# A change to a kernel

A Trainium2 kernel in raw Bass. Each change is traced through the code before it is run; then its result is given, and at the end why.

## The inputs

From the reference program:

~~~python
D_MODEL = 1024
BATCH = 1
SEQ = 256
DEPTH = 4
CHUNK = 64
N_MIXERS = 3
ALPHA = (2.0 * DEPTH) ** 0.25
BETA = (8.0 * DEPTH) ** -0.25
LN_EPS = 1e-5
RMS_EPS = 1e-5
N_SSD_LAYERS = (DEPTH + 2) // 3
N_SWA_LAYERS = (DEPTH + 1) // 3
N_CA_LAYERS = DEPTH // 3
SSD_D_INNER = 2 * D_MODEL
SSD_HEAD_DIM = 64
SSD_N_HEADS = SSD_D_INNER // SSD_HEAD_DIM
SSD_N_GROUPS = 4
SSD_HEADS_PER_GROUP = SSD_N_HEADS // SSD_N_GROUPS
SSD_D_STATE = 128
SSD_CONV = 4
SSD_CONV_DIM = SSD_D_INNER + 2 * SSD_N_GROUPS * SSD_D_STATE
SSD_IN_DIM = SSD_D_INNER + SSD_CONV_DIM + SSD_N_HEADS
SWA_N_HEADS = 16
SWA_N_KV_HEADS = 4
SWA_HEAD_DIM = D_MODEL // SWA_N_HEADS
SWA_GROUP = SWA_N_HEADS // SWA_N_KV_HEADS
SWA_WINDOW = 128
SWA_BAND_CHUNKS = SWA_WINDOW // CHUNK
SWA_IN_DIM = (SWA_N_HEADS + 2 * SWA_N_KV_HEADS) * SWA_HEAD_DIM
CA_N_HEADS = 16
CA_HEAD_DIM = D_MODEL // CA_N_HEADS
CA_PREV_CHUNKS = 8
CA_BAND = (CA_PREV_CHUNKS + 1) * CHUNK
CA_REL_CLIP = 128
MOE_N_EXPERTS = 16
~~~

The reference program's inputs, by name, type and shape:

~~~text
x: float32 [1, 256, 1024]
ssd_w_in: float32 [2, 1024, 5152]
ssd_conv_w: float32 [2, 4, 3072]
ssd_conv_b: float32 [2, 3072]
ssd_dt_bias: float32 [2, 32]
ssd_a_log: float32 [2, 32]
ssd_d_skip: float32 [2, 32]
ssd_norm_w: float32 [2, 2048]
ssd_w_out: float32 [2, 2048, 1024]
swa_w_in: float32 [1, 1024, 1536]
swa_sinks: float32 [1, 16]
swa_w_out: float32 [1, 1024, 1024]
ca_w_in: float32 [1, 1024, 3072]
ca_rel_bias: float32 [1, 16, 192]
ca_w_out: float32 [1, 1024, 1024]
router_w: float32 [1024, 16]
router_bias: float32 [16]
moe_w_gate: float32 [4, 16, 1024, 256]
moe_w_up: float32 [4, 16, 1024, 256]
moe_w_down: float32 [4, 16, 256, 1024]
ln_mix_g: float32 [4, 1024]
ln_mix_b: float32 [4, 1024]
ln_ffn_g: float32 [4, 1024]
ln_ffn_b: float32 [4, 1024]
~~~

## The kernel

This version passes the check below. Parts that the changes do not touch are left out, as marked.

~~~python
from contextlib import ExitStack
import concourse.bass as bass
from concourse import mybir
F32 = mybir.dt.float32
BF16 = mybir.dt.bfloat16
F32R = mybir.dt.float32r
I32 = mybir.dt.int32
ALU = mybir.AluOpType
ACT = mybir.ActivationFunctionType
AX = mybir.AxisListType
P = 128
D = 1024
T = 256
TT = T // P
KT = D // P
DEPTH = 4
CH = 64
ALPHA = (2.0 * DEPTH) ** 0.25
# ... lines 19 to 25 stand in the diff
CT_X = DI // P
CT_BC = XBC // P
CONV = 4
AH = 16
DH = 64
KVH = 4
REL_CLIP = 128
N_REL = CH - 1 + REL_CLIP + 1
NEG = -1.0e30
NE = 16
FF = D // 4
# ... lines 37 to 42 stand in the diff
PEEL = 2
CAP = CH
# ... lines 45 to 51 stand in the diff
N_IN = {SSD: (DI + XBC) // 256, SWA: 6, CA: 12}
N_OUT = {SSD: 8, SWA: 4, CA: 4}
UNIT0 = []
PROJ0 = []
_u = _p = 0
for _k in KINDS:
    UNIT0.append(_u)
    PROJ0.append(_p)
    _u += N_IN[_k] + N_OUT[_k]
    _p += N_IN[_k]
N_UNITS = _u
def trunk(nc, a, out):
    ctx = ExitStack()
    with ctx:
        def sb(name, shape, dt=F32):
            return ctx.enter_context(nc.sbuf_tensor(name, shape, dt))
        def sem(name):
            return ctx.enter_context(nc.semaphore(name))
        ring = sb("ring", [P, RING, UW])
        x = sb("x", [P, TT, D])
        ln_gb = sb("ln_gb", [P, 2, D])
# ... lines 73 to 77 left out
        d_rows = sb("d_rows", [CT_X, 2, 2])
# ... lines 79 to 87 left out
        rs = sb("rs", [P, TT])
        iota_c = sb("iota_c", [P, 2 * CAP])
        ident_r = sb("ident_r", [P, P], F32R)
        pick = sb("pick", [2 * NH, NH], F32R)
        ones_r = sb("ones_r", [P, P], F32R)
        triu_r = sb("triu_r", [P, P], F32R)
# ... lines 94 to 102 stand in the diff
            return moe_ctx.enter_context(nc.sbuf_tensor(name, shape, dt))
        slot_tok = mb("slot_tok", [P, NE, T], BF16)
        x_hi = mb("x_hi", [P, TT, D], F32R)
        x_lo = mb("x_lo", [P, TT, D], F32R)
        w_hi = [mb(f"{n}_hi", [P, UW], F32R) for n in ("gate", "up")]
        w_lo = [mb(f"{n}_lo", [P, UW], F32R) for n in ("gate", "up")]
# ... lines 109 to 123 left out
        y_hi = mb("y_hi", [P, 2, D], F32R)
        y_lo = mb("y_lo", [P, 2, D], F32R)
        moe_ctx.close()
        top = [0]
        def take(n, reset=None):
# ... lines 129 to 131 left out
            assert top[0] <= ARENA
# ... lines 133 to 136 left out
        sz = take(CT_X * T).rearrange("p (c t) -> p c t", t=T)
        xdt = take(TT * DI).rearrange("p (a c) -> p a c", a=TT)
        cbm = take(NG * SC).rearrange("p (g c) -> p g c", g=NG)
        seg = take(HB * SC).rearrange("p (g c) -> p g c", g=HB)
        dec = take(HB * SC).rearrange("p (g c) -> p g c", g=HB)
        mm_ = take(HB * SC).rearrange("p (g c) -> p g c", g=HB)
        dts = take(8 * TT * NH).rearrange("p (n c) -> p n c", n=8)
        par_rows = xdt[:, 0, 0:4 * P].rearrange("p (j n c) -> p j n c", j=2, n=2)
        gsum = take(NG * T, 0).rearrange("p (g t) -> p g t", g=NG)
# ... lines 146 to 150 left out
        v = take(TT * D).rearrange("p (a c) -> p a c", a=TT)
        oT = take(8 * T).rearrange("p (c t) -> p c t", t=T)
# ... lines 153 to 156 left out
        revx = take(384)
        rel = take(N_REL)
        ps = [ctx.enter_context(nc.psum_tensor(f"ps{i}", [P, 512], F32)) for i in range(8)]
        rev_dram = nc.dram_tensor("rev_dram", (AH, CH, 384), F32, kind="Internal").ap()
        loaded = [sem(f"loaded{s}") for s in range(RING)]
# ... lines 162 to 168 stand in the diff
            "dt_ps", "dt_abs", "dt_exp", "dt_u", "dt_ln", "dt_sb", "cum_ps", "cum_sb", "conv_acc", "conv_done",
            "cb_ps", "cb_sb", "xs_ps", "xdt_sb", "bc_ps", "seg_sb", "dec_sb", "m_sb", "y_ps", "y2_sb", "sq_sb",
            "ss_ps", "ss_sb", "ss_root", "yn_sb",
            "bias_sb", "rel_in", "rev_sb", "rev_out", "bias_in0", "bias_in1", "s_ps", "max_sb", "exp_sb", "p_sb", "pt_ps", "pt_sb", "o_ps", "o_sb",
            "rt_ps", "rt_exp", "gates_sb", "store", "pool_step")}
# ... lines 174 to 176 left out
            return par[:, j, 96 + t:97 + t]
        def par_cb(j, tile):
            return par[:, j, 96 + 32 + tile:97 + 32 + tile]
        def par_nw(j, t):
            return par[:, j, 96 + 64 + t:97 + 64 + t]
# ... lines 182 to 194 stand in the diff
        def landed(u):
            return sum(slot(n) == slot(u) for n in range(u + 1))
        def landed_moe(gw, o, e, n):
            return (gw * NE + o) * (16 * UPE // RING) + 16 * ((e * UPE + n) // RING + 1)
        def down_half(t, half):
            return t.rearrange("p (f n) -> p f n", f=FT)[:, :, half * 512:half * 512 + 512]
        lo_sems = (("gate_lo", 2), ("up_lo", 2), ("down_lo", 2))
        block = ctx.enter_context(nc.Block())
        @block.sync
        def _(sp):
            def put(u, src, g):
                L = max(n for n in range(DEPTH) if UNIT0[n] <= u)
                n = u - UNIT0[L]
# ... lines 208 to 212 left out
                dst = ring[:, slot(u), :].rearrange("p (a b) -> p a b", a=src.shape[1])
                if u == 1:
                    sp.wait_ge(S["x_in"], 16)
                sp.dma_start(dst, src).then_inc(loaded[slot(u)], 16)
# ... lines 217 to 231 left out
            for L in range(DEPTH):
                kind = KINDS[L]
                u = UNIT0[L]
                if kind == SSD:
                    j = occ[L]
                    for n, (what, i) in enumerate(order):
# ... lines 238 to 240 left out
                elif kind == SWA:
                    for n in range(N_IN[SWA]):
                        put(u + n, w_in_unit(a["swa_w_in"][0], 256 * n), g)
                    wo = a["swa_w_out"][0]
                else:
                    for n in range(N_IN[CA]):
                        put(u + n, w_in_unit(a["ca_w_in"][0], 256 * n), g)
                    wo = a["ca_w_out"][0]
                u += N_IN[kind]
                for n in range(N_OUT[kind]):
# ... lines 251 to 256 left out
                last = UNIT0[L] + N_IN[kind] + N_OUT[kind]
                views = (gate_v, up_v, down_v)
                def expert(gw, o, e, n):
                    k = e * UPE + n
                    if k < RING:
                        sp.wait_ge(*used(max(u for u in range(last - RING, last) if slot(u) == k)))
                    name, per = lo_sems[n]
                    sp.wait_ge(S[name], (gw * NE + o + (E0 + e - RING // UPE + 1)) * per)
                    dst = ring[:, k % RING, :]
# ... lines 266 to 285 left out
                sp.wait_ge(S["nwin_sb"], L + 1)
# ... lines 287 to 295 left out
        def _(pe):
            def unit_wait(u):
                pe.wait_ge(loaded[slot(u)], 16 * landed(u))
            def unit(u, r):
                return ring[:, slot(u), :].rearrange("p (a b) -> p a b", a=r)
            def turn_x(n):
# ... lines 302 to 306 left out
                for kp in range(4):
                    for k in (2 * kp, 2 * kp + 1):
                        for tt in range(TT):
                            c = (k % 2) * T + tt * P
                            t = pe.transpose(ps[kp][:, c:c + P], x[:, tt, k:D:KT], ident[:])
                    t.then_inc(S["xt_ps"], 1)
            def project_in(u, pg):
                unit_wait(u)
                if pg >= 4:
                    pe.wait_ge(S["proj_free"], pg - 3)
                w = unit(u, KT)
                for c in range(2):
                    for k in range(KT):
# ... lines 320 to 338 stand in the diff
                pe.wait_ge(S["par_rows_d"], 2)
                for j in range(2):
                    pe.transpose(ps[7][:, 176 * j:176 * j + 96], par_rows[0:96, j, 0, :], ident[0:96, 0:96])
                    t = pe.transpose(ps[7][:, 176 * j + 96:176 * j + 176], par_rows[0:80, j, 1, :], ident[0:80, 0:80])
                t.then_inc(S["par_ps"], 1)
# ... lines 344 to 346 left out
            def xt_wait(n):
                pe.wait_ge(S["xt_sb"], 4 * (n + 1))
            def ssd(L):
                j = occ[L]
                pg0 = PROJ0[L]
                u0 = UNIT0[L]
# ... lines 353 to 361 left out
                for n in range(4):
                    project_in(u0 + n, pg0 + n).then_inc(S["proj_ready"], 1)
# ... lines 364 to 373 left out
                for n in range(4, 12):
                    project_in(u0 + n, pg0 + n).then_inc(S["proj_ready"], 1)
                pe.wait_ge(S["conv_done"], j * CT_BC + 8)
                pe.wait_ge(S["cum_sb"], 2 * (j + 1))
                for g in range(NG):
                    bt, c_t = cv[:, CT_X + g, :], cv[:, CT_X + NG + g, :]
# ... lines 380 to 382 left out
                for n in range(12, 20):
                    project_in(u0 + n, pg0 + n).then_inc(S["proj_ready"], 1)
                pe.wait_ge(S["conv_done"], j * CT_BC + 24)
                for q in range(8):
                    tt, c4 = q % 2, q // 2
                    if q < 4:
                        pe.wait_ge(S["cb_sb"], NG * j + q + 1)
# ... lines 390 to 394 left out
                def bc(h):
                    if h == 0:
                        pe.wait_ge(S["proj_free"], pg0 + 20)
# ... lines 398 to 401 left out
                def yh(h):
# ... lines 403 to 405 left out
                    if h % 4 == 0 and h >= 16:
                        pe.wait_ge(S["y2_sb"], j * CT_X + 2 * (h // 4 - 3))
# ... lines 408 to 411 left out
                    pe.matmul(o[:, c:c + T], xdt[:, 0, h * DH:h * DH + DH], mm_[:, h % HB, 0:T], start=True, stop=False)
                    t = pe.matmul(o[:, c + P:c + T], xdt[:, 1, h * DH:h * DH + DH], mm_[:, h % HB, T:SC],
                                  start=False, stop=True)
                    t.then_inc(S["y_ps"], 1)
                def sumsq(g):
                    if g >= 1:
                        pe.wait_ge(S["ss_sb"], j * NG + g)
                    for c in range(4):
                        pe.wait_ge(S["sq_sb"], j * CT_X + 4 * g + c + 1)
# ... lines 421 to 428 left out
                    yh(h)
                    if h % 8 == 4 and h >= 8:
                        sumsq(h // 8 - 1)
                def ready(ct):
                    if ct == 0:
# ... lines 434 to 441 stand in the diff
                pg0, u0 = PROJ0[L], UNIT0[L]
                xt_wait(2 * L)
                nqk = 5 if kind == SWA else 8
                for n in range(nqk):
                    project_in(u0 + n, pg0 + n).then_inc(S["proj_ready"], 1)
                for n in range(nqk, N_IN[kind]):
                    pg = pg0 + n
                    unit_wait(u0 + n)
                    pe.wait_ge(S["proj_free"], pg - 3)
                    w = unit(u0 + n, KT)
# ... lines 452 to 455 left out
                    t.then_inc(S["proj_ready"], 1)
                pe.wait_ge(S["proj_free"], pg0 + N_IN[kind])
# ... lines 458 to 488 left out
                scores(0)
                scores(1)
                for h in range(AH):
                    turn_p(h)
                    if h + 2 < AH:
# ... lines 494 to 500 stand in the diff
                    for k in range(KT):
                        t = pe.matmul(ps[4][:, tt * NE:tt * NE + NE], xT[:, k, tt * P:tt * P + P], w_rt[:, k, :],
                                      start=k == 0, stop=k == KT - 1)
                t.then_inc(S["rt_ps"], 1)
                if L == 0:
                    pe.wait_ge(S["zeroed"], 6)
# ... lines 507 to 511 left out
                pe.matmul(ps[5][:, 2 * NE:3 * NE], ones_r[:, :], chosen[:, 1, :], start=False, stop=True)\
                    .then_inc(S["pos_ps"], 1)
                pe.wait_ge(S["nwin_sb"], L + 1)
# ... lines 515 to 518 left out
                pe.wait_ge(S["xlo_sb"], L + 1)
                def gather(bank, kp, pair):
                    for k in (2 * kp, 2 * kp + 1):
                        o = ps[bank][:, (k % 2) * T:(k % 2) * T + T].rearrange("p (e m c) -> p e m c", e=PAIR, m=2)
                        for part, src in enumerate((x_hi, x_lo)):
                            for tt in range(TT):
                                t = pe.matmul(o[:, :, part, :], src[:, tt, k:D:KT], disp[:, tt, pair, 0:CAP],
                                              start=tt == 0, stop=tt == TT - 1)
                    t.then_inc(S["fill_ps"], 1)
                def gate_up(gw, o, e):
                    E = gw * NE + o + (E0 + e)
                    pe.wait_ge(S["fill_sb"], gw * FILLS + o * 2 + (3 + 4 * (e // PAIR)))
                    pe.wait_ge(S["htl_sb"], E)
                    for n, (hi_ready, lo_ready, done) in enumerate((("gate_hi", "gate_lo", "gate_used"),
                                                                    ("up_hi", "up_lo", "up_used"))):
                        for k in range(KT):
# ... lines 535 to 537 left out
                            if n == 0 and k == KT - 2:
                                pe.wait_ge(S["fill_sb"], gw * FILLS + o * 2 + (4 + 4 * (e // PAIR)))
                            for m, w in enumerate((w_hi[n], w_lo[n])):
# ... lines 541 to 551 left out
                def down(gw, o, e):
# ... lines 553 to 555 left out
                    for half in range(2):
                        pe.wait_ge(S["down_hi"], 2 * E + half + 1)
                        pe.wait_ge(S["down_lo"], 2 * E + half + 1)
                        for f in range(FT):
                            for m, w in enumerate((w_hi[2], w_lo[2])):
                                c = f * D + half * 512
                                t = pe.matmul(ps[1 + half][:, :], hi_lo_h[:, f, :, :].rearrange("p m c -> p (m c)"), w[:, c:c + 512],
                                              start=f == 0 and m == 0, stop=f == FT - 1 and m == 1)
                        t.then_inc(S["yp_ps"], 1)
                def combine(gw, o, e):
                    E = gw * NE + o + (E0 + e)
                    pe.wait_ge(S["sel_tok"], E + 1)
                    for half in range(2):
                        pe.wait_ge(S["ylo_sb"], 2 * E + half + 1)
                        for tt in range(TT):
                            for y in (y_hi, y_lo):
                                t = pe.matmul(ps[4 + 2 * tt + half][:, :], sel[:, e % 2, tt * P:tt * P + P],
                                              y[:, e % 2, half * 512:half * 512 + 512], start=False, stop=False,
                                              skip_group_check=True)
                    t.then_inc(S["comb_ps"], 1)
                def slots(gw):
                    pe.wait_ge(S["gates_hl"], L + 1)
                    pe.wait_ge(S["disp_sb"], gw * 2 + 2)
# ... lines 579 to 582 left out
                    t.then_inc(S["gates_ps"], 1)
                    for q in range(NE // 2):
                        if q >= 3:
                            pe.wait_ge(S["tok_v" if (q - 3) % 2 else "tok_a"], gw * 4 + ((q - 3) // 2 + 1))
                        elif q == 2:
                            pe.wait_ge(S["gs_sb"], gw + 1)
# ... lines 589 to 592 left out
                        t.then_inc(S["pro_ps"], 1)
                    pe.wait_ge(S["tok_a"], gw * 4 + 4)
                    pe.wait_ge(S["tok_v"], gw * 4 + 4)
                def step(gw, o, e):
# ... lines 597 to 602 left out
                    for r in range(2):
                        if e < NE - PAIR:
                            n = 2 * (e % PAIR) + r
                            pair = bass.ds(o + (e // PAIR + 1) * PAIR, PAIR)
                            pe.wait_ge(S["fill_sb"], gw * FILLS + o * 2 + (4 + 4 * (e // PAIR) + n))
# ... lines 608 to 613 left out
                with pe.Fori(g, g1) as gw:
                    pe.wait_ge(S["disp_sb"], gw * 2 + 1)
                    for kp in range(4):
                        gather(kp, kp, slice(0, PAIR))
# ... lines 618 to 631 left out
            for L in range(DEPTH):
                if KINDS[L] == SSD:
# ... lines 634 to 641 left out
        def _(act):
# ... lines 643 to 654 left out
                act.dma_start(par_rows[64:80, j, 1, :], a["ssd_norm_w"][j].rearrange("(c p) -> c p", p=P)).then_inc(S["par_in"], 16)
            act.dma_start(d_rows[:, :, :], a["ssd_d_skip"].rearrange("j (c r) -> c j r", r=2)).then_inc(S["par_in"], 16)
            act.dma_start(a_row[0:1, :, :], a["ssd_a_log"].rearrange("(o j) h -> o j h", o=1)).then_inc(S["par_in"], 16)
            def xt_evac(n):
                for kp in range(4):
# ... lines 660 to 665 stand in the diff
                    act.activation(rs[:, tt:tt + 1], mv[:, tt, 1:2], ACT.Sqrt).then_inc(S["ln_root"], 1)
            def ssd(L):
                j = occ[L]
                pg0 = PROJ0[L]
                def silu_conv(n):
# ... lines 671 to 683 left out
                for n in range(12):
                    act.wait_ge(S["proj_ready"], pg0 + n + 1)
# ... lines 686 to 688 left out
                    act.activation(xbc[:, s:s + 2, 3:259], ps[(pg0 + n) % 4][:, :].rearrange("p (a t) -> p a t", a=2),
                                   ACT.Copy).then_inc(S["proj_free"], 1)
                    if n >= 1:
                        silu_conv(n - 1)
                silu_conv(11)
                for n in range(12, 20):
                    act.wait_ge(S["proj_ready"], pg0 + n + 1)
# ... lines 696 to 701 stand in the diff
                        act.wait_ge(S["m_sb"], j * NH + h - HB + 1)
                    act.activation(dec[:, h % HB, :], seg[:, h % HB, :], ACT.Exp).then_inc(S["dec_sb"], 1)
                    if h % 4 == 2 and h >= 4:
                        square(j, h // 4 - 1)
# ... lines 706 to 712 stand in the diff
            def square(j, q):
                for c in (2 * q, 2 * q + 1):
                    act.wait_ge(S["y2_sb"], j * CT_X + c + 1)
                    if c >= 4:
                        act.wait_ge(S["ss_ps"], j * NG + c // 4)
                    act.activation(sq[:, c % 4, :], sz[:, c, :], ACT.Square).then_inc(S["sq_sb"], 1)
            def attention(L):
                m = att[L]
                kind = KINDS[L]
                pg0 = PROJ0[L]
                scale = float(DH) ** -0.5
                for n in range(4):
                    act.wait_ge(S["proj_ready"], pg0 + n + 1)
                    act.activation(qT[:, 2 * n:2 * n + 2, :], ps[(pg0 + n) % 4][:, :].rearrange("p (a t) -> p a t", a=2),
                                   ACT.Copy, scale=scale).then_inc(S["proj_free"], 1)
                if kind == SWA:
                    act.wait_ge(S["proj_ready"], pg0 + 5)
                    bank = ps[(pg0 + 4) % 4]
                    for g in range(KVH):
                        src = bank[DH * (g % 2):DH * (g % 2) + DH, (g // 2) * T:(g // 2) * T + T]
                        for half in range(2):
                            ins = act.activation(kT[DH * half:DH * half + DH, g, :], src, ACT.Copy)
                            if g == KVH - 1 and half == 1:
                                ins.then_inc(S["proj_free"], 1)
                    nv = 5
                else:
                    for n in range(4, 8):
                        act.wait_ge(S["proj_ready"], pg0 + n + 1)
                        act.activation(kT[:, 2 * n - 8:2 * n - 6, :],
                                       ps[(pg0 + n) % 4][:, :].rearrange("p (a t) -> p a t", a=2),
                                       ACT.Copy).then_inc(S["proj_free"], 1)
                    nv = 8
                for n in range(nv, N_IN[kind]):
                    act.wait_ge(S["proj_ready"], pg0 + n + 1)
# ... lines 747 to 752 stand in the diff
                    act.activation(lg[:, b, 0:P], lg[:, b, 0:P], ACT.Exp, bias=hst[:, b, 0:1],
                                   accum_out=hst[:, b, 2:3])
                    if kind == SWA:
                        act.activation(hst[:, b, 4:6], hst[:, b, 0:2], ACT.Exp, bias=sinks[:, h:h + 1])
                    act.activation(lg[:, b, P:SC], lg[:, b, P:SC], ACT.Exp, bias=hst[:, b, 1:2],
                                   accum_out=hst[:, b, 3:4]).then_inc(S["exp_sb"], 1)
                    act.wait_ge(S["pt_ps"], AH * m + h + 1)
                    if h >= 2:
                        act.wait_ge(S["o_ps"], AH * m + h - 1)
                    act.activation(pT[:, b, :], ps[2 + b][:, 0:SC], ACT.Copy).then_inc(S["pt_sb"], 1)
                    if h % 4 == 3:
                        act.wait_ge(S["o_ps"], AH * m + h + 1)
# ... lines 765 to 770 stand in the diff
                    c = slice(s * UW // 2, (s + 1) * UW // 2)
                    act.wait_ge(S["gate_used"], (gw * NE + o) * 2 + (2 * (E0 + e) + s - 1))
                    act.activation(w_hi[0][:, c], ring[:, e * UPE % RING, c], ACT.Copy).then_inc(S["gate_hi"], 1)
            def down_high(gw, o, e, half):
                act.wait_ge(loaded_moe[(e * UPE + 2) % RING], landed_moe(gw, o, e, 2))
                act.wait_ge(S["yp_ps"], (gw * NE + o) * 2 + (2 * (E0 + e) + half - 1))
                act.activation(down_half(w_hi[2][:, :], half), down_half(ring[:, (e * UPE + 2) % RING, :], half), ACT.Copy)\
                    .then_inc(S["down_hi"], 1)
            def moe(L, g):
                act.activation(x_hi[:, :, :], x[:, :, :], ACT.Copy).then_inc(S["xhi_sb"], 1)
# ... lines 781 to 783 left out
                act.wait_ge(S["nwin_sb"], L + 1)
                g1 = act.snap(g + act.value_load(nwin[0:1, 0:1], min_val=1, max_val=T // CAP))
                def fill_evac(gw, o, n, buf, kp, bank):
                    act.wait_ge(S["fill_ps"], gw * FILLS + o * 2 + (n + 1))
                    act.activation(xg[:, buf, 2 * kp:2 * kp + 2, :, :].rearrange("p k e c -> p (k e c)"),
                                   ps[bank][:, :], ACT.Copy).then_inc(S["fill_sb"], 1)
                def step(gw, o, e):
# ... lines 791 to 793 left out
                    if e < NE:
                        act.wait_ge(S["up_used"], 2 * E + 2)
                        act.activation(fold[:, :], ps[0][CAP:P, :], ACT.Copy).then_inc(S["fold_sb"], 1)
                    if e == 0:
                        for q in range(0, NE // 2, 2):
                            act.wait_ge(S["pro_ps"], gw * (NE // 2) + (q + 1))
                            act.activation(slot_tok[:, 2 * q:2 * q + 2, :],
                                           ps[SLOT_BANKS[q % 3]][:, :].rearrange("p (e t) -> p e t", e=2), ACT.Copy)\
                                .then_inc(S["tok_a"], 1)
                    if 1 <= e <= NE:
                        act.wait_ge(S["comb_ps"], E - 2)
                        if e == 1:
                            act.wait_ge(S["tok_a"], gw * 4 + 4)
                            act.wait_ge(S["tok_v"], gw * 4 + 4)
                        act.activation(sel[:, (e - 1) % 2, :].unsqueeze(1), slot_tok[:, bass.ds(o + (e - 1), 1), :], ACT.Copy)\
                            .then_inc(S["sel_tok"], 1)
                    for half in range(2):
                        if 1 <= e <= NE:
                            c = slice(half * 512, half * 512 + 512)
                            act.wait_ge(S["yp_ps"], 2 * E + (half - 1))
                            act.activation(y_hi[:, (e - 1) % 2, c], ps[1 + half][:, :], ACT.Copy).then_inc(S["yhi_sb"], 1)
                        if half == 0 and e < NE:
                            act.wait_ge(S["sum_sb"], E + 1)
                            act.activation(sil[:, :], gu[:, 0:FF], ACT.Silu).then_inc(S["sil_sb"], 1)
                    for r in range(2):
# ... lines 819 to 822 left out
                        if r == 0 and e < NE:
                            act.wait_ge(S["ht_ps"], E + 1)
                            act.activation(hi_lo_h[:, :, 0, :], ps[0][:, 0:FT * CAP].rearrange("p (f c) -> p f c", f=FT),
                                           ACT.Copy).then_inc(S["hth_sb"], 1)
# ... lines 827 to 847 left out
            for L in range(DEPTH):
                if KINDS[L] == SSD:
# ... lines 850 to 860 left out
        def _(dve):
# ... lines 862 to 867 left out
            for to, of in ((ident_r, ident[:, :]), (ones_r, ones[:, :]), (triu_r, triu[:, 0:P])):
                dve.tensor_copy(to[:, :], of).then_inc(S["zeroed"], 1)
            for n in range(2):
                dve.tensor_copy(pick[n * NH:n * NH + NH, :], ident[0:NH, 0:NH]).then_inc(S["zeroed"], 1)
            dve.memset(zero[:, :].bitcast(F32), 0.0).then_inc(S["zeroed"], 1)
            dve.wait_ge(S["par_in"], 16 * 8)
            dve.wait_ge(S["pool_step"], 1)
            for j in range(2):
                dve.tensor_copy(par_rows[0:CT_X, j, 1, :].rearrange("c (r q) -> c r q", r=2),
                                d_rows[:, j, :].unsqueeze(2).to_broadcast([CT_X, 2, DH])).then_inc(S["par_rows_d"], 1)
            dve.wait_ge(S["par_ps"], 1)
# ... lines 879 to 884 stand in the diff
                for tt in range(TT):
                    for half in range(2):
                        c = slice(half * 512, half * 512 + 512)
                        dve.scalar_tensor_tensor(x[:, tt, c], x[:, tt, c], ALPHA, ps[4 + 2 * tt + half][:, :],
                                                 ALU.mult, ALU.add).then_inc(S["res_done"], 1)
                for tt in range(TT):
                    for half in range(2):
                        c = slice(half * 512, half * 512 + 512)
                        dve.wait_ge(S["res_done"], 4 * n + 2 * tt + half + 1)
                        ins = dve.bn_stats(st[:, tt, half, :], x[:, tt, c])
# ... lines 895 to 897 left out
                dve.wait_ge(S["lngb_in"], 32 * (n + 1))
                for tt in range(TT):
                    dve.wait_ge(S["ln_root"], TT * n + tt + 1)
                    dve.reciprocal(rs[:, tt:tt + 1], rs[:, tt:tt + 1]).then_inc(S["ln_rs"], 1)
                    link(dve.scalar_tensor_tensor(x[:, tt, :], x[:, tt, :], mv[:, tt, 0:1], ln_gb[:, 0, :],
                                                  ALU.subtract, ALU.mult))
# ... lines 904 to 906 left out
            def ssd(L):
# ... lines 908 to 917 left out
                link(dve.scalar_tensor_tensor(dts[:, 7, :], dts[:, 4, :], 1.0, dts[:, 2, :], ALU.subtract, ALU.subtract))
                link(dve.reciprocal(dts[:, 2, :], dts[:, 4, :]))
                link(dve.tensor_tensor(dts[:, 7, :], dts[:, 7, :], dts[:, 2, :], ALU.mult))
                link(dve.tensor_tensor(dts[:, 6, :], dts[:, 6, :], dts[:, 7, :], ALU.subtract))
# ... lines 922 to 928 left out
                def conv(n):
                    dve.wait_ge(S["proj_free"], PROJ0[L] + n + 1)
# ... lines 931 to 953 left out
                for lo_c, hi_c, src in ((0, T, 0), (T, SC, P)):
                    ins = dve.tensor_tensor(acT[NH:2 * NH, lo_c:hi_c], ps[6][0:NH, src:T], acT[NH:2 * NH, lo_c:hi_c].bitcast(F32),
                                            ALU.subtract)
# ... lines 957 to 959 left out
                for g in range(NG):
                    dve.wait_ge(S["cb_ps"], NG * j + g + 1)
# ... lines 962 to 971 left out
                def gating(c):
# ... lines 973 to 975 left out
                    dve.tensor_tensor(sz[:, c, :], ytmp[:, c % 2, :], sz[:, c, :], ALU.mult).then_inc(S["y2_sb"], 1)
                def mean_square(g):
                    dve.wait_ge(S["ss_ps"], NG * j + g + 1)
                    dve.tensor_scalar(gsum[:, g, :], ps[3][:, (g % 2) * T:(g % 2) * T + T], 1.0 / (DI // NG), EPS,
                                      ALU.mult, ALU.add).then_inc(S["ss_sb"], 1)
                def group_norm(g):
                    dve.wait_ge(S["ss_root"], NG * j + g + 1)
                    link(dve.reciprocal(gsum[:, g, :], gsum[:, g, :]))
# ... lines 984 to 989 stand in the diff
                    dve.wait_ge(S["bc_ps"], j * NH + h + 1)
                    if h >= HB:
                        dve.wait_ge(S["dec_sb"], j * NH + h - HB + 1)
                    dve.tensor_scalar(seg[:, h % HB, 0:T], ps[h % 3][:, 0:T], acs[:, 0, h:h + 1], 0.0,
                                      ALU.subtract, ALU.min).then_inc(S["seg_sb"], 1)
                    dve.tensor_scalar(seg[:, h % HB, T:SC], ps[h % 3][:, T:SC], acs[:, 1, h:h + 1], 0.0,
                                      ALU.subtract, ALU.min).then_inc(S["seg_sb"], 1)
                    if h % 4 == 1 and h >= 4:
                        gating(2 * (h // 4) - 2)
                        gating(2 * (h // 4) - 1)
                    if h in (15, 23, 31):
                        mean_square(h // 8 - 1)
# ... lines 1002 to 1010 stand in the diff
                if kind == CA:
                    dve.wait_ge(S["rel_in"], 16)
                    dve.tensor_copy(revx[0:AH, 0:127], rel[0:AH, N_REL - 1:N_REL].to_broadcast([AH, 127]))
                    dve.tensor_copy(revx[0:AH, 127:127 + N_REL], rel[0:AH, ::-1])
                    dve.tensor_copy(revx[0:AH, 127 + N_REL:384], rel[0:AH, 0:1].to_broadcast([AH, 384 - 127 - N_REL]))\
                        .then_inc(S["rev_sb"], 1)
                for h in range(AH):
# ... lines 1018 to 1036 left out
                    else:
                        dve.tensor_scalar(hst[:, b, 0:2], hst[:, b, 6:8], -1.0, None, ALU.mult).then_inc(S["max_sb"], 1)
                    dve.wait_ge(S["exp_sb"], AH * m + h + 1)
                    if kind == SWA:
                        link(dve.tensor_tensor(hst[:, b, 2:4], hst[:, b, 2:4], hst[:, b, 4:6], ALU.add))
                    link(dve.reciprocal(hst[:, b, 8:10], hst[:, b, 2:4]))
# ... lines 1043 to 1048 stand in the diff
                    dve.wait_ge(S[("gate_hi", "up_hi")[n]], (gw * NE + o) * 2 + (2 * (E0 + e) + s + 1))
                    dve.tensor_tensor(w_lo[n][:, c], ring[:, (e * UPE + n) % RING, c], w_hi[n][:, c].bitcast(F32),
                                      ALU.subtract).then_inc(S[("gate_lo", "up_lo")[n]], 1)
            def up_high(gw, o, e):
                dve.wait_ge(loaded_moe[(e * UPE + 1) % RING], landed_moe(gw, o, e, 1))
                for s in range(2):
                    c = slice(s * UW // 2, (s + 1) * UW // 2)
                    dve.wait_ge(S["up_used"], (gw * NE + o) * 2 + (2 * (E0 + e) + s - 1))
                    dve.tensor_copy(w_hi[1][:, c], ring[:, (e * UPE + 1) % RING, c]).then_inc(S["up_hi"], 1)
            def moe(L, g):
# ... lines 1059 to 1063 left out
                dve.wait_ge(S["xhi_sb"], L + 1)
                dve.tensor_tensor(x_lo[:, :, :], x[:, :, :], x_hi[:, :, :].bitcast(F32), ALU.subtract).then_inc(S["xlo_sb"], 1)
# ... lines 1066 to 1086 left out
                link(dve.tensor_scalar(small(11, 4), best, 1.0, -NEG, ALU.subtract, ALU.mult))
# ... lines 1088 to 1100 left out
                dve.tensor_tensor(gates[:, :, :, 1], R(0), gates[:, :, :, 0].bitcast(F32), ALU.subtract).then_inc(S["gates_hl"], 1)
                dve.wait_ge(S["pos_ps"], L + 1)
# ... lines 1103 to 1105 left out
                dve.tensor_scalar(posm[:, :, :], posm[:, :, :], -1.0, None, ALU.add).then_inc(S["posm_sb"], 1)
# ... lines 1107 to 1110 left out
                dve.tensor_copy(nwin[0:1, 0:1], m1[0:1, 13:14]).then_inc(S["nwin_sb"], 1)
                dve.wait_ge(S["nwin_sb"], L + 1)
                dve.wait_ge(S["posm_sb"], L + 1)
                g1 = dve.snap(g + dve.value_load(nwin[0:1, 0:1], min_val=1, max_val=T // CAP))
                def y_low(gw, o, e, half):
                    E = gw * NE + o + (E0 + e)
                    c = slice(half * 512, half * 512 + 512)
                    dve.wait_ge(S["yhi_sb"], 2 * E + half + 1)
                    dve.tensor_tensor(y_lo[:, e % 2, c], ps[1 + half][:, :], y_hi[:, e % 2, c].bitcast(F32), ALU.subtract)\
                        .then_inc(S["ylo_sb"], 1)
                def step(gw, o, e):
# ... lines 1122 to 1127 left out
                    if e == 0:
                        dve.wait_ge(S["gates_ps"], gw + 1)
                        dve.tensor_reduce(gate_slot[:, :], ps[1][:, 0:2 * NE].rearrange("p (e m) -> p e m", m=2), AX.X, ALU.add)\
                            .then_inc(S["gs_sb"], 1)
                        for q in range(1, NE // 2, 2):
                            dve.wait_ge(S["pro_ps"], gw * (NE // 2) + (q + 1))
                            dve.tensor_copy(slot_tok[:, 2 * q:2 * q + 2, :],
                                            ps[SLOT_BANKS[q % 3]][:, :].rearrange("p (e t) -> p e t", e=2)).then_inc(S["tok_v"], 1)
                        dve.wait_ge(S["gs_sb"], gw + 1)
# ... lines 1137 to 1146 left out
                    if e < NE:
                        dve.wait_ge(S["hth_sb"], E + 1)
                        dve.tensor_tensor(hi_lo_h[:, :, 1, :], ps[0][:, 0:FT * CAP].rearrange("p (f c) -> p f c", f=FT),
                                          hi_lo_h[:, :, 0, :].bitcast(F32), ALU.subtract).then_inc(S["htl_sb"], 1)
                    if e + 1 < NE:
                        low(gw, o, e + 1, 1)
                def one_hot_slots(experts):
                    n = experts.stop - experts.start
                    dve.tensor_tensor(disp[:, :, experts, :],
                                      posm[:, :, experts].unsqueeze(3).to_broadcast([P, TT, n, 2 * CAP]),
                                      iota_c[:, :].unsqueeze(1).unsqueeze(1).to_broadcast([P, TT, n, 2 * CAP]), ALU.is_equal)\
                        .then_inc(S["disp_sb"], 1)
                with dve.Fori(g, g1) as gw:
                    dve.wait_ge(S["comb_ps"], gw * NE + E0)
                    one_hot_slots(slice(0, PAIR))
                    one_hot_slots(slice(PAIR, NE))
# ... lines 1163 to 1166 left out
                    dve.wait_ge(S["disp_sb"], gw * 2 + 2)
                    dve.tensor_scalar(posm[:, :, :], posm[:, :, :], -float(CAP), None, ALU.add).then_inc(S["win_done"], 1)
                    dve.wait_ge(S["win_done"], gw + 1)
# ... lines 1170 to 1179 left out
                dve.nop().then_inc(S[name], E0 * n)
            dve.nop().then_inc(S["h_sb"], E0 - 1)
            g = 0
            for L in range(DEPTH):
                if KINDS[L] == SSD:
# ... lines 1185 to 1191 stand in the diff
                norm(2 * L + 1)
        @block.gpsimd
        def _(pool):
            pool.dma_start(x[:], a["x"][0].rearrange("(t p) d -> p t d", p=P)).then_inc(S["x_in"], 16)
            pool.dma_start(w_rt[:, :, :], a["router_w"].rearrange("(p k) e -> p k e", k=KT)).then_inc(S["rt_in"], 16)
# ... lines 1197 to 1209 left out
            def gains(n):
# ... lines 1211 to 1213 left out
                for i, w in enumerate((g, b)):
                    pool.dma_start(ln_gb[:, i, :], a[w][n // 2:n // 2 + 1, :].to_broadcast([P, D])).then_inc(S["lngb_in"], 16)
            def ssd(L):
                j = occ[L]
                for h in range(NH):
                    pool.wait_ge(S["dec_sb"], j * NH + h + 1)
                    pool.wait_ge(S["cb_sb"], NG * (j + 1))
                    if h >= HB:
                        pool.wait_ge(S["y_ps"], j * NH + h - HB + 1)
                    pool.tensor_tensor(mm_[:, h % HB, :], dec[:, h % HB, :], cbm[:, h // HPG, :], ALU.mult)\
                        .then_inc(S["m_sb"], 1)
            def mask(rows, b, cols, at):
                pool.memset(bias[rows, b, cols], NEG).then_inc(S["bias_sb"], 1)
                pool.wait_ge(S["bias_sb"], at)
            def swa():
# ... lines 1229 to 1236 left out
                mask(slice(0, CH), 0, slice(CH, P), 1)
                mask(slice(0, CH), 0, slice(P + 3 * CH, SC), 2)
                mask(slice(0, P), 0, slice(P, P + CH), 3)
                mask(slice(CH, P), 0, slice(P + CH, P + 2 * CH), 4)
            def ca():
                pool.wait_ge(S["ln_done"], TT * 4)
                pool.dma_start(rel[0:AH, :], a["ca_rel_bias"][0]).then_inc(S["rel_in"], 16)
                for b in range(2):
                    mask(slice(0, CH), b, slice(CH, P), 5 + 2 * b)
                    mask(slice(0, CH), b, slice(P + 3 * CH, SC), 6 + 2 * b)
                pool.wait_ge(S["rev_sb"], 1)
                pool.dma_start(rev_dram, revx[0:AH, :].unsqueeze(1).to_broadcast([AH, CH, 384])).then_inc(S["rev_out"], 16)
            def moe(L, g):
                pool.wait_ge(S["nwin_sb"], L + 1)
                g1 = pool.snap(g + pool.value_load(nwin[0:1, 0:1], min_val=1, max_val=T // CAP))
                with pool.Fori(g, g1) as gw:
                    with pool.Fori(0, NE // BODY) as i:
                        for b in range(BODY):
                            for half in range(2):
                                pool.wait_ge(S["down_hi"], (gw * NE + i * BODY) * 2 + (2 * (E0 + b) + half + 1))
                                w, hi, lo = (down_half(t, half)
                                             for t in (ring[:, (b * UPE + 2) % RING, :], w_hi[2][:, :], w_lo[2][:, :]))
                                pool.tensor_tensor(lo, w, hi.bitcast(F32), ALU.subtract).then_inc(S["down_lo"], 1)
# ... lines 1260 to 1263 left out
            for L in range(DEPTH):
                if KINDS[L] == SSD:
                    ssd(L)
                elif KINDS[L] == SWA:
# ... lines 1268 to 1277 left out
def kernel(**inputs):
# ... lines 1279 to 1288 left out
    out = nc.dram_tensor("out", (T, D), _mybir.dt.float32, kind="ExternalOutput").ap()
    trunk(nc, aps, out)
    r = _run(nc, [arrays], core_ids=[0])
    return r.results[0]["out"].reshape(1, T, D)
~~~

## The check

Each version is built for the chip and then run in the instruction-level simulator with its race detector on. The run must end, and the outputs must be finite and agree with the reference within bounds. A version can fail by a data race, a semaphore race, a deadlock, NaN or inf, wrong values, a read of memory that it has not written, or a refusal by the build. The simulator fills memory that was never written with NaN and refuses most reads of bytes that still belong to an earlier tile.

## Change 1, to the kernel above

~~~diff
--- before.py
+++ after.py
@@ -19,7 +19,7 @@
 EPS = 1e-5
 DI = 2 * D
 NH = 32
-HB = 4
+HB = 3
 NG = 4
 HPG = NH // NG
 XBC = DI + 2 * NG * 128
@@ -37,6 +37,7 @@
 FT = FF // P
 UW = 2048
 RING = 6
+LB = 4
 UPE = 3
 BODY = 4
 SLOT_BANKS = (2, 3, 1)
@@ -45,7 +46,7 @@
 PAIR = 2
 E0 = 2
 FILLS = 4 * NE // PAIR
-ARENA = 26400
+ARENA = 24900
 SC = P + T
 SSD, SWA, CA = 0, 1, 2
 KINDS = [i % 3 for i in range(DEPTH)]
@@ -94,9 +95,13 @@
         zero = sb("zero", [1, 512], F32R)
         nwin = sb("nwin", [1, 1], I32)
         mix_ctx = ExitStack()
+        with nc.sbuf_tensor("lhs_parts", [P, LB, 2, T], F32R) as lhs_parts:
+            pass
         xT = mix_ctx.enter_context(nc.sbuf_tensor("xT", [P, KT, T], F32))
         arena = mix_ctx.enter_context(nc.sbuf_tensor("arena", [P, ARENA], F32))
         acT = mix_ctx.enter_context(nc.sbuf_tensor("acT", [2 * NH, SC], F32R))
+        out_hi = mix_ctx.enter_context(nc.sbuf_tensor("out_hi", [P, 2, D], F32R))
+        out_lo = mix_ctx.enter_context(nc.sbuf_tensor("out_lo", [P, 2, D], F32R))
         mix_ctx.close()
         moe_ctx = ExitStack()
         def mb(name, shape, dt=F32):
@@ -162,7 +167,7 @@
         loaded_moe = [sem(f"loaded_moe{s}") for s in range(RING)]
         S = {n: sem(n) for n in (
             "consts", "par_in", "w_dt_in", "par_rows_d", "par_ps", "par_sb", "a_exp", "a_ps", "a_sb", "rt_in", "x_in",
-            "xt_ps", "xt_sb", "proj_ready", "proj_free", "lngb_in", "out_used", "pos_ps", "nwin_sb", "disp_sb", "xhi_sb", "xlo_sb", "pro_ps", "fill_ps", "fill_sb", "tok_a", "tok_v", "gates_ps", "gates_hl", "gs_sb", "win_done", "posm_sb", "zeroed",
+            "xt_ps", "xt_sb", "proj_ready", "proj_free", "lngb_in", "out_used", "out_hi", "out_lo", "lhs_hi", "lhs_lo", "pos_ps", "nwin_sb", "disp_sb", "xhi_sb", "xlo_sb", "pro_ps", "fill_ps", "fill_sb", "tok_a", "tok_v", "gates_ps", "gates_hl", "gs_sb", "win_done", "posm_sb", "zeroed",
             "gate_used", "up_used", "ht_ps", "yp_ps", "comb_ps", "gate_hi", "down_hi", "fold_sb", "sil_sb", "hth_sb", "yhi_sb", "sel_sb", "sel_tok",
             "up_hi", "gate_lo", "up_lo", "sum_sb", "h_sb", "htl_sb", "ylo_sb", "down_lo", "res_done",
             "ln_stats", "ln_root", "ln_rs", "ln_done", "dve_step", "act_step",
@@ -182,13 +187,15 @@
         occ = {0: 0, 3: 1}
         att = {1: 0, 2: 1}
         order = [("xbc", n) for n in (8, 9, 10, 11, 0, 1, 2, 3, 4, 5, 6, 7)] + [("z", n) for n in range(8)]
+        def tile0(L):
+            return 2 * sum(N_OUT[k] for k in KINDS[:L])
         def used(u):
             L = max(n for n in range(DEPTH) if UNIT0[n] <= u)
             n = u - UNIT0[L]
             if n < N_IN[KINDS[L]]:
                 return S["proj_ready"], PROJ0[L] + n + 1
             n -= N_IN[KINDS[L]]
-            return S["out_used"], sum(N_OUT[k] for k in KINDS[:L]) + n + 1
+            return S["out_lo"], tile0(L) + 2 * n + 2
         def slot(u):
             L = max(n for n in range(DEPTH) if UNIT0[n] <= u)
             return (u - UNIT0[L]) % RING
@@ -320,19 +327,19 @@
                         t = pe.matmul(ps[pg % 4][:, c * T:c * T + T], w[:, k, c * P:c * P + P], xT[:, k, :],
                                       start=k == 0, stop=k == KT - 1)
                 return t
-            def project_out(L, lhs, n_ct, ready):
-                u0 = UNIT0[L] + N_IN[KINDS[L]]
-                for n in range(n_ct // 2):
-                    unit_wait(u0 + n)
-                    w = unit(u0 + n, 2)
-                    for r in range(2):
-                        ct = 2 * n + r
-                        ready(ct)
-                        for tt in range(TT):
-                            for half in range(2):
-                                t = pe.matmul(ps[4 + 2 * tt + half][:, :], lhs[:, ct, tt * P:tt * P + P],
-                                              w[:, r, half * 512:half * 512 + 512],
-                                              start=ct == 0, stop=ct == n_ct - 1)
+            def project_out(L, n_ct, ready):
+                for ct in range(n_ct):
+                    q = tile0(L) + ct
+                    ready(ct)
+                    pe.wait_ge(S["lhs_lo"], q + 1)
+                    pe.wait_ge(S["out_lo"], q + 1)
+                    for tt in range(TT):
+                        tok = slice(tt * P, tt * P + P)
+                        for half in range(2):
+                            c = slice(half * 512, half * 512 + 512)
+                            for n, (part, w) in enumerate(((0, out_hi), (0, out_lo), (1, out_hi))):
+                                t = pe.matmul(ps[4 + 2 * tt + half][:, :], lhs_parts[:, ct % LB, part, tok], w[:, ct % 2, c],
+                                              start=ct == 0 and n == 0, stop=ct == n_ct - 1 and n == 2)
                     t.then_inc(S["out_used"], 1)
             def parameters():
                 pe.wait_ge(S["par_in"], 16 * 8)
@@ -434,8 +441,7 @@
                         pe.wait_ge(S["y2_sb"], CT_X * (j + 1))
                     if ct == 1:
                         sumsq(NG - 1)
-                    pe.wait_ge(S["yn_sb"], j * CT_X + ct + 1)
-                project_out(L, sz, CT_X, ready)
+                project_out(L, CT_X, ready)
             def attention(L):
                 m = att[L]
                 kind = KINDS[L]
@@ -494,7 +500,7 @@
                         scores(h + 2)
                     pv(h)
                 pe.wait_ge(S["o_sb"], 4 * (m + 1))
-                project_out(L, oT, 8, lambda ct: None)
+                project_out(L, 8, lambda ct: None)
             def moe(L, g):
                 xt_wait(2 * L + 1)
                 for tt in range(TT):
@@ -660,6 +666,19 @@
                     act.wait_ge(S["xt_ps"], 4 * n + kp + 1)
                     act.activation(xT[:, 2 * kp:2 * kp + 2, :], ps[kp][:, :].rearrange("p (a t) -> p a t", a=2), ACT.Copy)\
                         .then_inc(S["xt_sb"], 1)
+            def out_high(L, ct):
+                q, u = tile0(L) + ct, UNIT0[L] + N_IN[KINDS[L]] + ct // 2
+                act.wait_ge(loaded[slot(u)], 16 * landed(u))
+                if q >= 2:
+                    act.wait_ge(S["out_used"], q - 1)
+                act.activation(out_hi[:, ct % 2, :], ring[:, slot(u), (ct % 2) * D:(ct % 2) * D + D], ACT.Copy)\
+                    .then_inc(S["out_hi"], 1)
+            def lhs_high(L, lhs, ct, ready, at):
+                q = tile0(L) + ct
+                act.wait_ge(S[ready], at)
+                if q >= LB:
+                    act.wait_ge(S["out_used"], q - LB + 1)
+                act.activation(lhs_parts[:, ct % LB, 0, :], lhs[:, ct, :], ACT.Copy).then_inc(S["lhs_hi"], 1)
             def norm(n):
                 for tt in range(TT):
                     act.wait_ge(S["ln_stats"], TT * n + tt + 1)
@@ -696,6 +715,8 @@
                     t0 = 2 * order[n][1]
                     act.activation(sz[:, t0:t0 + 2, :], ps[(pg0 + n) % 4][:, :].rearrange("p (a t) -> p a t", a=2),
                                    ACT.Silu).then_inc(S["proj_free"], 1)
+                out_high(L, 0)
+                out_high(L, 1)
                 for h in range(NH):
                     act.wait_ge(S["seg_sb"], 2 * (j * NH + h + 1))
                     if h >= HB:
@@ -706,7 +727,12 @@
                 for g in range(NG - 1):
                     root(j, g)
                 square(j, 7)
-                root(j, NG - 1)
+                for ct in range(CT_X):
+                    if ct == 6:
+                        root(j, NG - 1)
+                    lhs_high(L, sz, ct, "yn_sb", j * CT_X + ct + 1)
+                    if ct + 2 < CT_X:
+                        out_high(L, ct + 2)
             def root(j, g):
                 act.wait_ge(S["ss_sb"], NG * j + g + 1)
                 act.activation(gsum[:, g, :], gsum[:, g, :], ACT.Sqrt).then_inc(S["ss_root"], 1)
@@ -747,6 +773,8 @@
                     c = 256 * (n - nv)
                     act.activation(v[:, :, c:c + 256], ps[(pg0 + n) % 4][:, :].rearrange("p (a t) -> p a t", a=2),
                                    ACT.Copy).then_inc(S["proj_free"], 1)
+                out_high(L, 0)
+                out_high(L, 1)
                 for h in range(AH):
                     act.wait_ge(S["max_sb"], AH * m + h + 1)
                     b = h % 2
@@ -765,6 +793,10 @@
                         c = h // 4
                         act.activation(oT[:, 2 * c:2 * c + 2, :], ps[4 + c][:, :].rearrange("p (a t) -> p a t", a=2),
                                        ACT.Copy).then_inc(S["o_sb"], 1)
+                for ct in range(8):
+                    lhs_high(L, oT, ct, "o_sb", 4 * m + ct // 2 + 1)
+                    if ct + 2 < 8:
+                        out_high(L, ct + 2)
             def gate_high(gw, o, e):
                 act.wait_ge(loaded_moe[e * UPE % RING], landed_moe(gw, o, e, 0))
                 for s in range(2):
@@ -879,6 +911,15 @@
             dve.tensor_copy(par[:, :, :].rearrange("p j c -> p (j c)"), ps[7][:, 0:2 * 176]).then_inc(S["par_sb"], 1)
             dve.wait_ge(S["a_ps"], 1)
             dve.tensor_copy(a_bc[:, :, :].rearrange("p a b -> p (a b)"), ps[6][:, 0:2 * NH]).then_inc(S["a_sb"], 1)
+            def out_low(L, ct):
+                q, u = tile0(L) + ct, UNIT0[L] + N_IN[KINDS[L]] + ct // 2
+                dve.wait_ge(S["out_hi"], q + 1)
+                dve.tensor_tensor(out_lo[:, ct % 2, :], ring[:, slot(u), (ct % 2) * D:(ct % 2) * D + D],
+                                  out_hi[:, ct % 2, :].bitcast(F32), ALU.subtract).then_inc(S["out_lo"], 1)
+            def lhs_low(L, lhs, ct):
+                dve.wait_ge(S["lhs_hi"], tile0(L) + ct + 1)
+                dve.tensor_tensor(lhs_parts[:, ct % LB, 1, :], lhs[:, ct, :], lhs_parts[:, ct % LB, 0, :].bitcast(F32),
+                                  ALU.subtract).then_inc(S["lhs_lo"], 1)
             def norm(n):
                 if n == 0:
                     dve.wait_ge(S["x_in"], 16)
@@ -984,6 +1025,11 @@
                     for c in range(4 * g, 4 * g + 4):
                         dve.scalar_tensor_tensor(sz[:, c, :], sz[:, c, :], par_nw(j, c), gsum[:, g, :],
                                                  ALU.mult, ALU.mult).then_inc(S["yn_sb"], 1)
+                def group_low(g):
+                    for c in range(4 * g, 4 * g + 4):
+                        lhs_low(L, sz, c)
+                        if c + 2 < CT_X:
+                            out_low(L, c + 2)
                 acs = dts[:, 7, :].rearrange("p (a h) -> p a h", a=TT)
                 dve.wait_ge(S["cum_sb"], 2 * (j + 1))
                 for h in range(NH):
@@ -1002,9 +1048,14 @@
                 gating(14)
                 gating(15)
                 group_norm(0)
-                mean_square(NG - 1)
+                out_low(L, 0)
+                out_low(L, 1)
                 for g in range(1, NG):
+                    group_low(g - 1)
+                    if g == 1:
+                        mean_square(NG - 1)
                     group_norm(g)
+                group_low(NG - 1)
             def attention(L):
                 m = att[L]
                 kind = KINDS[L]
@@ -1043,6 +1094,12 @@
                     dve.tensor_scalar(lg[:, b, 0:P], lg[:, b, 0:P], hst[:, b, 8:9], None, ALU.mult)
                     dve.tensor_scalar(lg[:, b, P:SC], lg[:, b, P:SC], hst[:, b, 9:10], None, ALU.mult)\
                         .then_inc(S["p_sb"], 1)
+                out_low(L, 0)
+                out_low(L, 1)
+                for ct in range(8):
+                    lhs_low(L, oT, ct)
+                    if ct + 2 < 8:
+                        out_low(L, ct + 2)
             def low(gw, o, e, n):
                 for s in range(2):
                     c = slice(s * UW // 2, (s + 1) * UW // 2)
@@ -1185,7 +1242,7 @@
                     ssd(L)
                 else:
                     attention(L)
-                dve.wait_ge(S["out_used"], sum(N_OUT[k] for k in KINDS[:L + 1]))
+                dve.wait_ge(S["out_used"], tile0(L + 1))
                 norm(2 * L)
                 g = moe(L, g)
                 dve.wait_ge(S["comb_ps"], g * NE + E0)
~~~

### Trace

1. The hunks in order.
 - `HB` 4→3: ring depth of `seg`, `dec` and `mm_`.
 - `LB = 4`; `ARENA` 26400→24900 floats.
 - `lhs_parts` [P,4,2,256] F32R opens and closes just before `xT`; `out_hi` and `out_lo` [P,2,1024] F32R follow `acT`.
 - Semaphores `out_hi`, `out_lo`, `lhs_hi`, `lhs_lo`; `tile0`; `used` returns `out_lo` for output units.
 - PE `project_out`: three F32R products per bank in ps[4..7], `out_used` once per ct. `ready` in ssd loses its `yn_sb` wait.
 - ACT: `out_high`, `lhs_high`, called in ssd and attention; `root(j, 3)` moves to ct 6.
 - DVE: `out_low`, `lhs_low`, `group_low`; `mean_square(3)` moves after `group_low(0)`; the wait before `norm` becomes `tile0(L + 1)`.

2. Counts. `N_OUT` is 8, 4, 4, 8, so `tile0` is 0, 16, 24, 32 and 48 at the end. PE increments `out_used` once per ct, giving 16, 8, 8, 16. These agree, also with the DVE wait. Every `tile0` is a multiple of 4, so `ct % LB` and `ct % 2` continue the global count q.

3. Does `lhs_parts` overwrite a live `xT`? It holds 4·2·256·4 = 8192 bytes and `xT` holds 8·256·4 = 8192, at the same start since the first was closed before the second opened. `xT` is read by projections and by the router. In ssd, ACT has waited `proj_ready` up to pg0+20 before the heads. `lhs_high` comes after the heads and waits `yn_sb`. In attention it waits all `N_IN` values of `proj_ready`. The dt product on PE is issued before the last projection, and MATMULs complete in program order by the Trainium skill's TensorE page.
 The other direction: `xt_evac(2L+1)` rewrites `xT` after `xt_ps`, which comes from transposes of the normalised x. DVE starts that norm only after `dve.wait_ge(S["out_used"], tile0(L + 1))`, so all PE reads of `lhs_parts` are over. DVE's own reads precede them through `lhs_lo`. Closed.

4. `out_hi`/`out_lo` overlay MoE buffers. Can layer L−1's MoE still use them when ACT runs `out_high(L, 0)`? DVE waits `comb_ps` at `g * NE + E0`, then norm, PE transposes, ACT evacuation and projections follow; ACT has waited every projection. Pool's `down_lo` work was waited by PE in `down`. In the other direction, MoE writes follow the norm, which follows the last `out_used`. Closed by those two DVE waits.

5. Space. Mix region before: 8192 + 105600 + 1536 = 115328. After: 8192 + 99600 + 1536 + 8192 + 8192 = 125712. MoE region from printed tensors: `slot_tok` 8192, `x_hi`/`x_lo` 16384, gate and up parts 32768, `y_hi`/`y_lo` 16384; printed uses imply third-part weights 16384, `xg` about 16384 (two buffers, 8·2·128 floats) and `disp` 16384, `sel` 2048. That sums to 124928 before `gu`, `sil`, `fold` and `hi_lo_h`, so the MoE side is probably still the larger and the peak hardly moves. The exact total cannot be formed because declarations are left out.

6. Arena assert. The three rings shrink by 3·384 = 1152 floats while the limit shrinks by 1500, so the old layout needed 348 spare. The printed takes total, with HB 3, sz 4096 + xdt 4096 + cbm 1536 + rings 3456 + dts 512 = 13696. The `xbc` and `cv` takes are left out, so this stays open but nothing printed breaks it.

7. HB = 3 hazards. `seg[h%3]`: DVE waits `dec_sb` j·32+h−2, meaning head h−3 was read. `dec[h%3]`: ACT waits `m_sb` of h−3. `mm_[h%3]`: Pool waits `y_ps` of h−3. All use `HB`.
 Deadlock? DVE at h=5 calls gating(0), (1), needing y of heads 0..3; seg 3 is already issued, so dec, m and y of 3 can follow. At h=15 `mean_square(0)` needs `sumsq(0)` after y(12): seg 12 is issued, and squares 0..3 ran at ACT h=6 and 10. ACT h=14 `square` c=4 needs `ss_ps` 1, again after y(12), whose dec is issued. At h=31 `mean_square(2)` needs y(28) and squares up to c=11, done at ACT h=26. PE's interleaving of `bc` and `yh` is left out; `bc` targets ps[h%3], which was already three deep, and depends on seg. No cycle in the printed waits.

8. SSD tail, L=0. DVE: group_norm(0) (yn 1..4), out_low 0 and 1 (out_hi 2 exists since before the heads). ACT: roots 0..2, square 7, lhs_high(0) on yn 1, then out_high(2) waits `out_used` 1. PE ct 0: y2 16, lhs_lo 1, out_lo 1. DVE lhs_low(0) gives lhs_lo 1, so PE runs and out_used is 1. ACT writes out_hi slot 0 (value 3), DVE out_low(2), lhs_low(1) after lhs_hi 2.
 PE ct 1 first does `sumsq(3)`: needs sq 16, produced by `square(j, 7)` earlier on ACT, and ss_sb 3, from DVE h=31. ss_ps becomes 4, ct 1 completes. ACT out_high(3) waits 2. ct 2 and 3 proceed likewise; out_high(5) waits out_used 4, all inputs available.
 DVE then does mean_square(3) (ss_ps 4 is there) and group_norm(1) with root 1, giving yn 5..8. ACT lhs_high(4) needs yn 5 and out_used 1.

9. Does the delayed root deadlock? ACT ct 6 waits ss_sb 4, written before group_norm(1), which ACT ct 4 already needed. group_norm(3) waits ss_root 4; before it DVE runs group_low(2), tiles 8..11, and ACT passed ct 6 by then. Last: lhs_high(15) waits yn 16 and out_used 12; no out_high follows ct 13. PE ct 15 gives 16. Closed.

10. Slot reuse on DVE: `out_low` and `lhs_low` have no `out_used` wait. `out_low(q)` waits out_hi q+1, whose ACT instruction waited out_used q−1, i.e. tile q−2 was read. `lhs_low` inherits q−3 the same way. `lhs_low` reads `sz` behind `lhs_hi`, which waited `yn_sb`. These waits also cover the same-engine read-after-write that the Vector page of the Trainium skill warns about.

11. Attention. ACT does out_high 0 and 1 before the heads; for L=1, q=16 waits 15 and q=17 waits 16, both met. lhs_high(ct) waits `4 * m + ct // 2 + 1`; o_sb c+1 covers tiles 2c and 2c+1. DVE out_low 0, 1 follow its head loop, then lhs_low(0); out_low(2) waits out_high(2), which waits PE tile 0, which needs only lhs_lo and out_lo of tile 0. No cycle.

12. Ring reuse. Units now go to SP on `out_lo` = tile0+2n+2, i.e. both halves subtracted; `out_low` waits `out_hi`, so ACT's read is also done. PE no longer reads the ring for output units. SSD unit 20 takes slot 2, last held by unit 14, released by proj_ready, so out_high(0) does not block. Unit 26 waits out_lo 2, produced without it.

13. Operands. `out_high` reads 1024 floats at (ct%2)·D, matching the old `unit(u, 2)` view. Matmuls are F32R against F32R, 128 by 512, one bank. Start only at ct 0, n 0; stop at ct last, n 2. Banks 4..7 are free by y2 16, or by o_sb in attention. Dropping only lo·lo keeps the error small.

14. Weighing. No fault on printed lines. Remaining risks are the unseen arena total and any unseen wait on the old `out_used` scale. The riskiest new access is ACT's write of `lhs_parts` over `xT`, closed by the `proj_ready` waits before it and `tile0(L + 1)` after. The forecast is a pass.

Verdict before the run: it passes the check (chance of passing: 82 in 100).

### Result

The version passed the check.

## Why change 1 passed

A near version deadlocked:

~~~text
DeadlockException: Deadlock detected!
simulate(): machine quiescent with 19 timeline(s) still parked — deadlock:
  core 0 I-102: parked on SemWait { wait: SyncWait { sync_type: semaphore, id: 130, ant_name: Some("out_lo"), wait_mode: sem_ge_imm, wait_value: Some(4), wait_reg: None }, receive_overhead_ns: 0 }
  core 0 I-12060: parked on SemWait { wait: SyncWait { sync_type: semaphore, id: 131, ant_name: Some("lhs_hi"), wait_mode: sem_ge_imm, wait_value: Some(1), wait_reg: None }, receive_overhead_ns: 7 }
[cut]
~~~

From that version to this one:

~~~diff
--- before.py
+++ after.py
@@ -728,6 +728,7 @@
                     root(j, g)
                 square(j, 7)
-                root(j, NG - 1)
                 for ct in range(CT_X):
+                    if ct == 6:
+                        root(j, NG - 1)
                     lhs_high(L, sz, ct, "yn_sb", j * CT_X + ct + 1)
                     if ct + 2 < CT_X:
~~~

The place most easily broken is the end of `ssd`. There ACT, DVE and PE feed each other through `lhs_hi`, `lhs_lo`, `out_used` and `ss_sb`.

`mean_square(NG - 1)` now follows `group_low(0)` on DVE, whose first wait is `lhs_hi` at 1. The line that keeps this right is `if ct == 6:` before `root(j, NG - 1)`: ACT issues `lhs_high` for tiles 0 to 5 first. PE can then finish tile 0, run `sumsq(3)` before tile 1, and let DVE raise `ss_sb` to 4. ACT reaches that wait at tile 6. DVE needs `ss_root` 4 only in `group_norm(3)`, after `group_low(2)`.

The near version ran `root(j, NG - 1)` straight after `square(j, 7)`. ACT then waited for `ss_sb` 4, while DVE waited for `lhs_hi` 1 ahead of its `mean_square(3)`. I-12060, parked on `lhs_hi` at 1, is likely `lhs_low` of tile 0. I-102, parked on `out_lo` at 4, is likely the SP load of unit 27, which waits for unit 21's two tiles, while only `out_low` 0 and 1 had run. The ACT wait is not in the printed part of the message. The rule comes from the code: a queue's wait must not need an increment that another queue issues only after this one's later instruction.

The trace in hindsight. The forecast was right. Steps 8 and 9 decided it: they walked tiles 0 to 15 with `sumsq(3)` before tile 1 and tested the delayed root against `ss_sb` 4 and `ss_root` 4. They did not try the root ahead of the tile loop, the order that deadlocked. Steps 3, 5, 6 and 7 rested partly on left-out lines: the dt product, the MoE declarations, the other arena takes and the `bc` and `yh` order. The pass settles the build space and arena assert, and shows no deadlock in the unseen interleaving; it proves nothing for the chip.

To carry over. When a change makes one engine's tail wait on new per-tile increments from another, check each older wait left before those increments, such as a last square root, for whether its producer now stands behind the first new tile.
